# A change to a kernel

A Trainium2 kernel in Tile. Each change is traced through the code before it is run; then its result is given, and at the end why.

## The inputs

From the reference program:

~~~python
D_MODEL = 1024
BATCH = 1
SEQ = 1024
DEPTH = 1
HEAD_DIM = 64
CONV_CH = 256
CONV_WIDTH = 31
N_Q_HEADS = 12
N_KV_HEADS = 4
Q_PER_KV = N_Q_HEADS // N_KV_HEADS
NSA_WIDTH = N_Q_HEADS * HEAD_DIM
MIX_WIDTH = CONV_CH + NSA_WIDTH
KV_WIDTH = N_KV_HEADS * HEAD_DIM
CMP_LEN = 32
CMP_STRIDE = 16
CMP_HIDDEN = 256
SEL_BLOCK = 64
SEL_TOPK = 8
WINDOW = 512
Q_BLOCK = 64
N_BRANCH = 3
FORCED_BONUS = 1000.0
D_FF = -(-8 * D_MODEL // (3 * 256)) * 256
IN_COLS = 2 * CONV_CH + NSA_WIDTH + 6 * KV_WIDTH + N_BRANCH * N_Q_HEADS
EPS = 1e-6
kernel_name = "hymba_conformer_nsa_alibi_trunk"
_drawn_inputs = setup_inputs
def setup_inputs(seed: int = 0) -> dict:
    key = jax.random.key(seed)
    ks = jax.random.split(key, 20)
    f32 = jnp.float32
    def nrm(k, shape, scale):
        return jax.random.normal(k, shape, f32) * scale
    return {
        "x": nrm(ks[0], (BATCH, SEQ, D_MODEL), 1.0),
        "attn_norm": 1.0 + nrm(ks[1], (DEPTH, D_MODEL), 0.05),
        "w_in": nrm(ks[2], (DEPTH, D_MODEL, IN_COLS), D_MODEL ** -0.5),
        "conv_w": nrm(ks[3], (DEPTH, CONV_WIDTH, CONV_CH), CONV_WIDTH ** -0.5),
        "conv_b": nrm(ks[4], (DEPTH, CONV_CH), 0.01),
        "conv_ln_g": 1.0 + nrm(ks[5], (DEPTH, CONV_CH), 0.05),
        "conv_ln_b": nrm(ks[6], (DEPTH, CONV_CH), 0.01),
        "cmp_k_pe": nrm(ks[7], (DEPTH, CMP_LEN, HEAD_DIM), 0.1),
        "cmp_k_w1": nrm(ks[8], (DEPTH, CMP_LEN, HEAD_DIM, CMP_HIDDEN), (CMP_LEN * HEAD_DIM) ** -0.5),
        "cmp_k_w2": nrm(ks[9], (DEPTH, CMP_HIDDEN, HEAD_DIM), CMP_HIDDEN ** -0.5),
        "cmp_v_pe": nrm(ks[10], (DEPTH, CMP_LEN, HEAD_DIM), 0.1),
        "cmp_v_w1": nrm(ks[11], (DEPTH, CMP_LEN, HEAD_DIM, CMP_HIDDEN), (CMP_LEN * HEAD_DIM) ** -0.5),
        "cmp_v_w2": nrm(ks[12], (DEPTH, CMP_HIDDEN, HEAD_DIM), CMP_HIDDEN ** -0.5),
        "w_out": nrm(ks[13], (DEPTH, MIX_WIDTH, D_MODEL), MIX_WIDTH ** -0.5),
        "ffn_norm": 1.0 + nrm(ks[14], (DEPTH, D_MODEL), 0.05),
        "w_gate_up": nrm(ks[15], (DEPTH, D_MODEL, 2 * D_FF), D_MODEL ** -0.5),
        "w_down": nrm(ks[16], (DEPTH, D_FF, D_MODEL), D_FF ** -0.5),
        "final_norm": 1.0 + nrm(ks[17], (D_MODEL,), 0.05),
    }
def setup_inputs(seed=0):
    import zlib
    import numpy as np
    out = dict(_drawn_inputs(seed))
    spreads = {}
    factors = {'conv_b': 8.0,
     'conv_ln_g': 2.922,
     'conv_ln_b': 21.595,
     'cmp_k_pe': 38.743,
     'cmp_v_pe': 2.899}
    for name, (base, spread) in spreads.items():
        noise = np.random.default_rng([zlib.crc32(name.encode()), seed]).standard_normal(out[name].shape)
        drawn = base * np.exp(spread * noise) if base else spread * noise
        out[name] = jnp.asarray(drawn.astype(out[name].dtype))
    for name, factor in factors.items():
        out[name] = (out[name] * factor).astype(out[name].dtype)
    return out
~~~

## The kernel

This version passes the check below. Parts that the changes do not touch are left out, as marked.

~~~python
import itertools
import math
from contextlib import ExitStack, contextmanager
import numpy as np
import concourse.bass as bass
import concourse.tile as tile
from concourse import mybir
from concourse.masks import make_identity
from concourse._compat import with_exitstack
F32 = mybir.dt.float32
F32R = mybir.dt.float32r
AF = mybir.ActivationFunctionType
ALU = mybir.AluOpType
AX = mybir.AxisListType
PSUM = bass.MemoryType.PSUM
P = 128
T = 1024
DM = 1024
NT = T // P
KT = DM // P
CONV = 256
WIDTH = 31
HEADS = 12
GROUPS = 4
REP = HEADS // GROUPS
HD = 64
DFF = 2816
NF = DFF // P
EPS = 1e-6
SCALE = HD ** -0.5
BIG = 2.0 ** 96
BIG_C = 2.0 ** 104
CLAMP = 2.0 ** 90
FORCED = 1000.0
NEG = -1.0e30
C_Q = 2 * CONV
C_KC = C_Q + HEADS * HD
C_VC = C_KC + 256
C_KS = C_VC + 256
C_VS = C_KS + 256
C_KW = C_VS + 256
C_VW = C_KW + 256
C_G = C_VW + 256
WCH = 1096
def _slopes(n):
    def pow2(m):
        start = 2.0 ** (-8.0 / m)
        return [start ** (i + 1) for i in range(m)]
    c = 2 ** math.floor(math.log2(n))
    s = pow2(n) if c == n else pow2(c) + pow2(2 * c)[0::2][: n - c]
    return [float(v) for v in np.asarray(s, dtype=np.float32)]
SLOPES = _slopes(HEADS)
RATIO_B = 0.82
RATIO_C = 1.6
RATIO_D = 1.3
LEAD_C = 8.0
LEAD_D = -32.0
FIRST_B = 48
CMP_AT = (5, 8, 11, 14, 17, 20, 23, 25)
CMP_LAT = 3
CMP_PRE = 2
LEAD = 5.0
MIXLAT = 6.0
CMP_LAT2 = 2
TICK = 5.0
SLOW0 = 36
PACE_B = 4
ACCS = "zs"
# ... lines 69 to 71 left out
PACE_C = 0
CONV_LAG = 5.0
STAGE_GAPS = 5.0, 0.7, 10.0, 0.0
PIECES = 4
@with_exitstack
def tile_hymba(ctx: ExitStack, tc, x, attn_norm, w_in, conv_w, conv_b, conv_ln_g, conv_ln_b,
# ... lines 78 to 80 left out
    dve, act, pool, pe, sp = nc.vector, nc.scalar, nc.gpsimd, nc.tensor, nc.sync
    def open_pool(name, side):
        stack = ExitStack()
        return stack, stack.enter_context(tc.tile_pool(name=name, bufs=1, side=side, reuse_waits="tile"))
    cp = ctx.enter_context(tc.tile_pool(name="const", bufs=1, side="left"))
    wp = ctx.enter_context(tc.tile_pool(name="weights", bufs=3, side="left"))
    ps = ctx.enter_context(tc.tile_pool(name="psum", bufs=4, space=PSUM))
    BANKS = {"s": 2, "t": 3, "o": 1, "z": 2}
    ALL = "".join(c for k in range(3) for c in "stoz" if k < BANKS[c] and c != "z") + "zz"
    def bank(name, tag="z"):
        return ps.tile([P, 512], F32, tag=tag, name=name, bufs=BANKS[tag])
# ... lines 92 to 97 left out
    hot_d = tc.dram_tile([16, T], F32, name="hot_d")
    bias_d = tc.dram_tile([GROUPS, 16, 512], F32, name="bias_d")
    pc_d = tc.dram_tile([GROUPS, 4, P, 2 * REP * P], F32, name="pc_d")
    ident = cp.tile([P, P], F32, name="ident")
    make_identity(nc, ident)
    mhalf = cp.tile([P, 1], F32, name="mhalf")
    dve.memset(mhalf, -0.5)
    qsc = cp.tile([P, HEADS // 2], F32, name="qsc")
    for h in range(HEADS):
        pool.memset(qsc[(h % 2) * HD:(h % 2 + 1) * HD, h // 2:h // 2 + 1], -SCALE / SLOPES[h])
    slo = cp.tile([P, HEADS], F32, name="slo")
    for h in range(HEADS):
        pool.memset(slo[:, h:h + 1], SLOPES[h])
    gates = cp.tile([P, NT, 36], F32, name="gates")
    kc = cp.tile([P, GROUPS, 2, 64], F32R, name="kc")
    vcs = cp.tile([P, GROUPS, 2, HD], F32R, name="vcs")
    base = cp.tile([P, T + 384], F32, name="base")
    MM = 0.216
    def run(gen):
        for _ in gen:
            pass
    phase = [0, 0]
    lastpe = [None]
    def mm(*args, **kw):
        lastpe[0] = pe.matmul(*args, **kw)
    class Drive:
        def __init__(self):
            self.t, self.sides = 0.0, []
        def side(self, gen, at=0.0):
            self.sides.append([max(self.t, at), gen])
        def step(self, s):
            with tc.issue_after(lastpe[0].ins):
                d = next(s[1], None)
            if d is None:
                self.sides.remove(s)
            else:
                s[0] = self.t + d
        def run(self, main):
            for d in main:
                self.t += d
                for s in list(self.sides):
                    if s[0] <= self.t:
                        self.step(s)
        def rest(self):
            while self.sides:
                self.step(self.sides[0])
    def weave(main, fill, ratio, lead=0.0, slow=iter(())):
        due, tick = -lead, 0.0
        for d in main:
            due += d * (ratio[phase[0]] if isinstance(ratio, tuple) else ratio)
            while due > 0:
                d2 = next(fill, None)
                if d2 is None:
                    break
                if d2 < 0:
                    due = 0.0
                    break
                due -= d2
            if ("conv", "in") in done and phase[1] >= SLOW0:
                tick += d
                while tick > TICK:
                    tick -= TICK
                    next(slow, None)
    class Feed:
        def __init__(self, loads, depth=3):
            self.loads, self.out, self.n, self.depth = loads, [], 0, depth
        def ahead(self, upto):
            while len(self.out) < min(upto, len(self.loads)):
                self.out.append(self.loads[len(self.out)]())
        def get(self, held=0):
            self.n += 1
            self.ahead(self.n - held + self.depth - 1)
            return self.out[self.n - 1]
    turn = [0, ACCS]
    def acc_bank(name):
        turn[0] += 1
        return bank(name, turn[1][turn[0] % len(turn[1])])
    pace = []
    def load_w(parts, a, b, eng=pool):
        raw = wp.tile([P, WCH], F32, tag="raw", name="w_raw", bufs=2)
        hi = wp.tile([P, WCH], F32R, tag="whi", name="w_hi")
        lo = wp.tile([P, WCH], F32R, tag="wlo", name="w_lo")
# ... lines 180 to 184 left out
        for c, src in parts:
# ... lines 186 to 192 left out
    lastlo = [None]
    def split(hi, lo, src):
        pair = act.copy(hi, src), dve.tensor_sub(lo, src, hi.bitcast(F32))
        lastlo[0] = pair[1]
        return pair
    def norm_rows(dst, src, grow, p, tmp, aside=False):
        ss = p.tile([P, 1], F32, tag="ss", name="ss", bufs=4)
        act.activation(tmp, src, AF.Square, accum_out=ss)
        rs = p.tile([P, 1], F32, tag="rs", name="rs", bufs=4)
        dve.tensor_scalar(rs, ss, 1.0 / DM, EPS, op0=ALU.mult, op1=ALU.add)
        pool.tensor_tensor(rs, rs, mhalf, op=ALU.pow)
        if aside:
            act.mul(dst, src, rs)
            pool.tensor_mul(dst, dst, grow)
        else:
            dve.scalar_tensor_tensor(dst, src, rs, grow, op0=ALU.mult, op1=ALU.mult)
        return rs
    def transpose_tile(src, hhi, hlo, col, tag="t"):
        for jj in range(2):
            b = bank("tp", tag)
            for k in range(4):
                pe.transpose(b[:, k * P:(k + 1) * P], src[:, (jj * 4 + k) * P:(jj * 4 + k + 1) * P], ident)
            b3 = b.rearrange("p (k t) -> p k t", k=4)
            done = split(hhi[jj][:, :, col:col + P], hlo[jj][:, :, col:col + P], b3)
        return done
    py_stack, py = open_pool("conv", "left")
# ... lines 219 to 222 left out
    def a4(name):
        return pa.tile([P, DM], F32, tag="a4", name=name, bufs=3)
    def t3(shape, dt, name, bufs=3):
        return p1.tile(shape, dt, tag=name, name=name, bufs=bufs)
    def quarters(h, w):
        if h:
            return [pm.tile([P, 4, 512], F32R, tag=("act", "x1")[w], name="h1", bufs=2) for _ in range(2)]
        return [pa.tile([P, 4, 512], F32R, name=f"h0_{w}_{j}") for j in range(2)]
    hhi = [quarters(h, 0) for h in range(2)]
    hlo = [quarters(h, 1) for h in range(2)]
    def win_chunk(c0):
        return load_w([(0, w_in[0, :, c0:c0 + P])], KT, P)
    def value_loads(c0, g0, engs=(pool, pool)):
        return [lambda kh=kh: load_w([(0, w_in[0, kh * 512:(kh + 1) * 512, c0:c0 + 256]),
                                      (256, w_in[0, kh * 512:(kh + 1) * 512, C_G + g0:C_G + g0 + 18])], 4, 274, engs[kh])
                for kh in range(2)]
    def value_tile(ws, g0, dst, t, behind=False):
        hf = t // 4
# ... lines 241 to 252 left out
        vv = p1.tile([P, GROUPS, 2, HD], F32R, tag="vv", name="vv", bufs=2)
# ... lines 254 to 256 left out
    def value_gates(g0, hf):
        gt = gates[:, hf * 4:hf * 4 + 4, g0:g0 + 18]
        act.activation(gt, gt, AF.Exp, scale=-1.0)
        dve.tensor_scalar(gt, gt, 1.0, None, op0=ALU.add)
        dve.reciprocal(gt, gt)
    def values(feed, g0, dst, hf):
        ws = [feed.get(), feed.get(1)]
        for t in range(hf * 4, hf * 4 + 4):
            yield from value_tile(ws, g0, dst, t)
        value_gates(g0, hf)
    xts, head = [], []
    def x_load(t):
        if t in (4, 5):
            xts.append(p2.tile([P, DM], F32, tag="xt", name="xt", bufs=2))
        else:
            if t % 2 == 0:
                pair[:] = [pa.tile([P, 2, DM], F32, tag="xc", name="xt", bufs=2)]
            xts.append(pair[0][:, t % 2, :])
        sp.dma_start(xts[t], x[0, t * P:(t + 1) * P, :])
    def head_rows(t):
        ss = pa.tile([P, 1], F32, tag="ss", name="ss", bufs=4)
        act.activation(a4("junk"), xts[t], AF.Square, accum_out=ss)
        rs = pa.tile([P, 1], F32, tag="rs", name="rs", bufs=4)
        dve.tensor_scalar(rs, ss, 1.0 / DM, EPS, op0=ALU.mult, op1=ALU.add)
        pool.tensor_tensor(rs, rs, mhalf, op=ALU.pow)
        return rs
    def head_half(t, rs, jj):
        q = slice(jj * 512, (jj + 1) * 512)
        return dve.scalar_tensor_tensor(xts[t][:, q], xts[t][:, q], rs, gain[jj], op0=ALU.mult, op1=ALU.mult)
# ... lines 286 to 288 left out
    g1 = pa.tile([1, DM], F32, name="g1")
    sp.dma_start(g1, attn_norm)
    one = pa.tile([1, P], F32, name="one")
# ... lines 292 to 319 left out
    rows = a4("rows")[:, :P]
# ... lines 321 to 326 left out
    def late_rows():
        for t in range(4, 8):
            with tc.issue_after(rows_in[0].ins), tc.issue_after(rows_in[1].ins):
                late[:] = [norm_rows(xts[t], xts[t], grow, pa, a4("junk"))]
            yield 4.0
            transpose_tile(xts[t], hhi[1], hlo[1], (t % 4) * P)
# ... lines 333 to 340 left out
    cols = py.tile([P, P], F32, name="cols")
# ... lines 342 to 344 left out
    cb = p1.tile([P, NT, 64], F32, name="cb")
    ft = p1.tile([P, NT, 16], F32, name="ft")
    def tables(late, gap):
        pool.tensor_copy(cb[:, 0, 0:1], late)
        pool.iota(cb, pattern=[[P, NT], [-16, 64]], base=0, channel_multiplier=1,
                  allow_small_or_imprecise_dtypes=True)
        yield gap
        pool.tensor_scalar(cb, cb, -15.5, None, op0=ALU.add)
        pool.affine_select(cb, cb, pattern=[[P, NT], [-16, 64]], compare_op=ALU.is_ge, fill=BIG_C,
                           base=-31, channel_multiplier=1)
# ... lines 355 to 385 left out
    def gemm_t(o, wh, wl, hf):
        n = 0
        for k in range(KT):
            for a, b in ((wh, hhi), (wl, hhi), (wh, hlo)):
                mm(o, a[:, k, :], b[hf][k // 4][:, k % 4, :], start=n == 0, stop=n == 3 * KT - 1)
                n += 1
                yield MM
    def project_d(feed, dst, row, halves, scaled=False):
        wh, wl = feed.get()
        for hf in halves:
            o = acc_bank("zo")
            yield from gemm_t(o, wh, wl, hf)
            zh = p1.tile([P, 512], F32R, tag="zh", name="zh", bufs=2)
            zl = p1.tile([P, 512], F32R, tag="zl", name="zl", bufs=2)
# ... lines 400 to 407 left out
    def compress_in(feed, pe_col, out):
        ws = [feed.get(), feed.get(1)]
        xh = pa.tile([P, 8, GROUPS, 68], F32R, tag="xc", name="xh", bufs=2)
        xl = pa.tile([P, 8, GROUPS, 68], F32R, tag="xc", name="xl", bufs=2)
# ... lines 412 to 415 left out
        for hf in range(2):
# ... lines 417 to 428 left out
    def silu(u, th):
        act.activation(th, u, AF.Tanh)
        dve.scalar_tensor_tensor(u, th, 1.0, u, op0=ALU.add, op1=ALU.mult)
    def compress(xh, xl, feed, w2, tag, out):
        hs = [bank("h0", tag), bank("h1", tag)]
        n = 0
        for jc in range(4):
            wh, wl = feed.get()
            if jc == 1:
                w2r = pa.tile([P, 2, HD], F32, tag="w2r", name="w2r")
# ... lines 439 to 447 left out
        ah = pa.tile([P, 2, 256], F32R, tag="ah", name="ah")
        al = pa.tile([P, 2, 256], F32R, tag="al", name="al")
        for ht in range(2):
            bc = pa.tile([P, 1], F32, tag="bc", name="bc", bufs=2)
            dve.tensor_scalar(bc, hs[ht][:, 64:65], 0.5, None, op0=ALU.mult)
            af, th = [pa.tile([P, 256], F32, tag="af", name="af", bufs=2) for _ in range(2)]
# ... lines 454 to 459 left out
        w2h = pa.tile([P, 2, P], F32R, tag="w2h", name="w2h")
        w2l = pa.tile([P, 2, P], F32R, tag="w2l", name="w2l")
# ... lines 462 to 464 left out
    def compress_k(ah, al, w2h, w2l):
        o = bank("kc", "o")
        n = 0
        for ht in range(2):
            for a, b in ((w2h, ah), (w2l, ah), (w2h, al)):
                pe.matmul(o[:, :256], a[:, ht, :], b[:, ht, :], start=n == 0, stop=n == 5)
                n += 1
        split(kc[:, :, 0, :], kc[:, :, 1, :], o[:, :256].rearrange("p (g n) -> p g n", g=GROUPS))
    def compress_v(ah, al, w2h, w2l):
        o = bank("vc", "o")
        dup = pa.tile([P, 2, 2, GROUPS, 2, 64], F32R, tag="xc", name="dup", bufs=2)
# ... lines 476 to 488 left out
    tail = py.tile([P, 2, 30], F32, name="tail")
    pool.memset(tail, 0.0)
    def conv_loads():
        return [lambda c=c: win_chunk(c) for ct in range(2) for c in (CONV + ct * P, ct * P)]
    def conv_in(feed, hf, wide=False):
        y = py.tile([P, 2, 30 + 512], F32, tag="y", name="y")
        pool.tensor_copy(y[:, :, 0:30], tail)
        for ct in range(2):
# ... lines 497 to 501 left out
            sg = p1.tile([P, 512], F32, tag="zh", name="sg", bufs=2)
# ... lines 503 to 508 left out
    def conv_taps(hf):
        y = ys[hf]
        accs = [py.tile([P, 512], F32, tag="cacc", name="cacc", bufs=2) for _ in range(2)]
        for ct in range(2):
# ... lines 513 to 516 left out
            for w0 in range(1, WIDTH, 2):
                c2 = cols[:, 2 * w0 + ct:2 * w0 + ct + 3]
                if pace:
                    c2 = py.tile([P, 3], F32, tag="c2", name="c2", bufs=4)
# ... lines 521 to 526 left out
        for _ in range(3):
# ... lines 528 to 530 left out
    def conv_tail(hf):
        accs = conv_accs[hf]
        for q4 in range(4):
# ... lines 534 to 537 left out
            st = py.tile([P, 6], F32, tag="st", name="st", bufs=2)
            dve.bn_stats(st, b[:, :256])
            mv = py.tile([P, 2], F32, tag="mv", name="mv", bufs=2)
            dve.bn_aggr(mv, st)
            rs = py.tile([P, 1], F32, tag="crs", name="crs", bufs=2)
            dve.tensor_scalar(rs, mv[:, 1:2], EPS, None, op0=ALU.add)
            pool.tensor_tensor(rs, rs, mhalf, op=ALU.pow)
            cn = py.tile([P, 256], F32, tag="cn", name="cn", bufs=2)
# ... lines 546 to 552 left out
            cf, th = [py.tile([P, 2, P], F32, tag="cn", name="cf", bufs=2) for _ in range(2)]
# ... lines 554 to 557 left out
            m2 = [py.tile([P, 2, P], F32R, tag=f"m{i}", name="m2") for i in range(2)]
# ... lines 559 to 563 left out
    done = set()
    def cmp_stage(g, qt):
# ... lines 566 to 582 left out
        m = p1.tile([P, 6], F32, tag="cm", name="cm", bufs=3)
        dve.tensor_reduce(m, s, axis=AX.X, op=ALU.min)
        dve.tensor_scalar(m, m, CLAMP, None, op0=ALU.min)
        bm = p1.tile([P, 6], F32, tag="bm", name="bm", bufs=3)
        dve.tensor_tensor(bm.rearrange("p (i r) -> p i r", r=REP), m.rearrange("p (i r) -> p i r", r=REP),
                          slo[:, g * REP:(g + 1) * REP].unsqueeze(1).to_broadcast([P, 2, REP]), op=ALU.mult)
        l = p1.tile([P, 6], F32, tag="cl", name="cl", bufs=3)
# ... lines 590 to 594 left out
        pool.tensor_tensor(s, s, l.unsqueeze(2).to_broadcast([P, 6, 64]), op=ALU.mult)
# ... lines 596 to 602 left out
        for v in range(3):
            pe.transpose(pt[:, v * P:(v + 1) * P], pg[:, 2 * v:2 * v + 2, :], ident)
        yield 0.33
        pt3 = pt[:, :384].rearrange("p (v q) -> p v q", q=P)
        for e in range(2):
            src = pt3[e * 64:(e + 1) * 64]
            act.copy(pct[0:64, :, e, :], src)
            dve.tensor_sub(pct[64:128, :, e, :], src, pct[0:64, :, e, :].bitcast(F32))
        sp.dma_start(pc_d[g, qt], pct.bitcast(F32).rearrange("p v e q -> p (v e q)"))
        done.add(("pc", g, qt))
        if qt < 2:
            return
        im = p1.tile([P, 2, 64], F32, tag="im", name="im", bufs=2)
        pool.tensor_tensor(im, s4[:, :, 0, :], s4[:, :, 1, :], op=ALU.add)
        pool.tensor_tensor(im, im, s4[:, :, 2, :], op=ALU.add)
        ib = p1.tile([P, 2, 16], F32, tag="ib", name="ib", bufs=2)
# ... lines 619 to 622 left out
        us = p1.tile([P, 2, 16], F32, tag="us", name="us", bufs=4)
        for il in range(2):
            mx = p1.tile([P, 8], F32, tag="mx", name="mx", bufs=2)
            dve.max(mx, ib[:, il, :])
            dve.match_replace(us[:, il, :], mx, ib[:, il, :], 4.0 * NEG)
        dve.tensor_tensor(us, us, ib, op=ALU.is_equal)
        chosen[g].append(us)
        if qt == 3:
            yield None
            ut = bank("ut", "t")
            for v in range(4):
                pe.transpose(ut[0:16, v * P:(v + 1) * P], chosen[g][v // 2][:, v % 2, :], ident)
            bt = p1.tile([16, 512], F32, tag="bt", name="bt")
            yield 0.43
            dve.tensor_scalar(bt, ut[0:16, :], BIG, None, op0=ALU.mult)
            sp.dma_start(bias_d[g], bt)
            done.add(("bias", g))
    chosen = [[] for _ in range(GROUPS)]
    def attention(p, bufs, extra, ratio):
        parts = ((0, 1, 2, 3), (4, 5, 6, 7))
        steps = [(part, g, i, br) for part in range(2) for g in range(GROUPS) for i in parts[part] for br in (1, 0)]
        kt, vt, q2s, pcts, prs, accs, both = {}, {}, {}, {}, {}, {}, {}
        def size(st):
            i = st[2]
            return i + 1 if st[3] == 0 else min(i + 1, 5)
        def load_pair(g, i):
            q2 = p.tile([P, REP, 2 * P], F32R, tag="q", name="q2", bufs=bufs["q"])
            for w in range(2):
                sp.dma_start(q2[w * 64:(w + 1) * 64].bitcast(F32),
                             q_d[w, g * 192:(g + 1) * 192, i * P:(i + 2) * P].rearrange("(r d) t -> d r t", d=HD))
            for j in range(2):
                q2s[g, i + j] = [[q2[:, r, j * P:(j + 1) * P]] * 2 for r in range(REP)]
        def load(st):
            part, g, i, br = st
            hf = i // 4
            ns = parts[part][-1] + 1
            if i == parts[part][0]:
                assert not hf or (("kv", g // 2) in done and ("v", g // 2) in done)
                src = (ks_d, kw_d)[br]
                kk = p.tile([P, 2, T], F32R, tag=f"k{br}", name="kt", bufs=bufs["k"])[:, :, :ns * P]
                kf = kk.bitcast(F32)
                sl = src[:, g * 64:(g + 1) * 64, :ns * P].rearrange("w d t -> d w t")
                sp.dma_start(kf[0:64], sl)
                if br == 1 or not hf:
                    sp.dma_start(kf[64:128], sl)
                else:
                    sp.dma_start(kf[64:128, 0, :], sl[:, 0, :])
                    sp.dma_start(kf[64:80, 1, :], hot_d)
                kt[part, g, br] = kk
                vv = p.tile([P, NT, P], F32R, tag=f"v{br}", name="vt", bufs=bufs["v"])[:, :ns, :]
                sp.dma_start(vv.bitcast(F32), (vs_d, vw_d)[br][:ns * P, g, :].rearrange("(k p) d -> p k d", p=P))
                vt[part, g, br] = vv
            if br == 1 and not hf:
                if g == 0 and i == 0:
                    load_pair(g, 0)
                elif i == 1:
                    load_pair(g, 2)
                elif i == 3 and g + 1 < GROUPS:
                    load_pair(g + 1, 0)
            elif br == 1:
                cols_i = slice(i * P, (i + 1) * P)
                q2 = p.tile([P, 2, REP, P], F32R, tag="q", name="q2", bufs=bufs["q"])
                qf = q2.bitcast(F32)
                qs = [q_d[w, g * 192:(g + 1) * 192, cols_i].rearrange("(r d) t -> d r t", d=HD) for w in range(2)]
                sp.dma_start(qf[0:64, 0], qs[0])
                sp.dma_start(qf[64:128, 0], qs[1])
                sp.dma_start(qf[0:64, 1], qs[0])
                assert ("bias", g) in done
                il = i - 4
                sp.dma_start(qf[64:80, 1], bias_d[g, :, il * P:(il + 1) * P].unsqueeze(1).to_broadcast([16, REP, P]))
                q2s[g, i] = [[q2[:, w, r, :] for w in range(2)] for r in range(REP)]
        def load_pct(st):
            part, g, i, br = st
            assert ("pc", g, i // 2) in done
            pct = p.tile([P, REP * P], F32R, tag="pct2", name="pct", bufs=2)
            sp.dma_start(pct.bitcast(F32), pc_d[g, i // 2, :, (i % 2) * REP * P:(i % 2 + 1) * REP * P])
            pcts[g, i] = pct
        def scores(st, r):
            part, g, i, br = st
            hf = i // 4
            if r == 0:
# ... lines 704 to 706 left out
            n = nk * P
            cut = {5: 384, 7: 384}.get(nk, 512)
            edges = [0, n] if n <= 512 else [0, cut, n]
            if r == 0:
                prs[st] = [p.tile([P, REP], F32, tag="l3", name="l3", bufs=26)]
            l3 = prs[st][0]
            q2, kk_ = q2s[g, i][r], kt[part, g, br]
            if hf:
                pr = p.tile([P, T], F32, tag="pr", name="pr", bufs=bufs["pr"])
            else:
                if br == 1:
                    both[g, i, r] = p.tile([P, T], F32, tag="pr", name="pr", bufs=bufs["pr"])
                pr = both[g, i, r][:, (1 - br) * 512:(2 - br) * 512]
            m = 3.0e38
            dur = 0.0
            for a, e in zip(edges, edges[1:]):
                s = bank("s", "s")
                sv = s[:, :e - a]
                kk = slice(k0 * P + a, k0 * P + e)
                pe.matmul(sv, q2[0], kk_[:, 0, kk], start=True, stop=False)
                if br == 0 and hf:
                    pe.matmul(sv, q2[1][0:80], kk_[0:80, 1, kk], start=False, stop=True)
                else:
                    pe.matmul(sv, q2[0], kk_[:, 1, kk], start=False, stop=True)
                dur += 2 * max(0.107, (e - a) / 2400.0)
                mn = p.tile([P, 1], F32, tag="m", name="m", bufs=16)
                t0 = T if br and nk == 5 and a == 0 else T - n + a
                dve.tensor_tensor_reduce(pr[:, a:e], sv, base[:, t0:t0 + e - a], SLOPES[g * REP + r], m,
                                         ALU.add, ALU.min, mn)
# ... lines 736 to 747 left out
        def transposed(st, kk):
            pt = bank("pt", "t")
            for r in range(REP):
                pe.transpose(pt[:, r * P:(r + 1) * P], prs[st][1 + r][:, kk * P:(kk + 1) * P], ident)
            ph = p.tile([P, REP * P], F32R, tag="ph", name="ph", bufs=bufs["ph"])
            pl = p.tile([P, REP * P], F32R, tag="pl", name="pl", bufs=bufs["ph"])
            split(ph, pl, pt[:, :384])
            return ph, pl
        def product(st, kk, ph, pl):
# ... lines 757 to 768 left out
            if last:
                ou = p.tile([P, 384], F32, tag="ou", name="ou")
                act.copy(ou[64:128, :], o[64:128, :384])
                dve.tensor_tensor(ou[0:64, :], o[0:64, :384], ou[64:128, :], op=ALU.add)
                oh = p.tile([P, 384], F32R, tag="oh", name="oh")
# ... lines 774 to 781 left out
        LAG = 2
        room = bufs["pr"] // REP
        def fits(n, want):
            used = sum(1 if st[2] >= 4 else 0.5 for st in steps[max(n, 0):want + 1])
            return math.ceil(used) <= room
# ... lines 787 to 822 left out
    def q_load(m):
        return lambda: win_chunk(C_Q + m * P)
    def kv_loads():
        return [lambda c=c, m=m: win_chunk(c + m * P) for m in range(2) for c in (C_KW, C_KS)]
    def kv_project(feed, hf):
        for m in range(2):
            for dst in (kw_d, ks_d):
                yield from project_d(feed, dst, m * P, (hf,))
    def stages_in(g):
        for qt in range(2):
            gaps = iter(STAGE_GAPS)
            for _ in cmp_stage(g, qt):
                yield next(gaps)
    def taps_in(n):
        taps = conv_taps(0)
        while True:
            with tc.issue_after(lastlo[0].ins):
                if next(taps, None) is None:
                    return
            yield n
    def in_turn(main, others, part):
        others = iter(others)
        for n, d in enumerate(main):
            yield d
            if n % part == part - 1:
                yield from next(others, ())
        for o in others:
            yield from o
    def w1_loads(w1):
        w1f = w1[0].rearrange("l d h -> (l d) h")
        return [lambda jc=jc: load_w([(0, w1f[jc * 512:(jc + 1) * 512, :])], 4, 256) for jc in range(4)]
    def mixed_in(a, b):
        return [ld for pair in itertools.zip_longest(a, b) for ld in pair if ld]
# ... lines 856 to 916 left out
    def ask(k, s):
        def go():
            while k and k not in done:
                next(fill)
            return next(s, None)
        return go
    def go_on(s):
        return lambda: next(s, None)
    def rest(s):
        def go():
            next(s, None)
            return sum(s, 0.0)
        return go
    stages = [(g, qt) for g in range(GROUPS) for qt in (2, 3)]
    extra = {}
    for (g, qt), at in zip(stages, CMP_AT):
# ... lines 933 to 936 left out
    SETS = ((0, 1, 2, 3), (4, 5, 6, 7))
    x1s, h2, pools, acts = {}, {}, {}, {}
    def out_loads():
        return [lambda kq=kq, ch=ch, c=c: load_w(
            [(0, w_out[0, (kq * 4 + 2 * c) * P:(kq * 4 + 2 * c + 2) * P, ch * 512:(ch + 1) * 512])], 2, 512)
            for kq in range(2) for ch in range(2) for c in range(2)]
    def out_loads_k(p):
        pairs = []
        def load(kt, ch):
            if kt % 2 == 0:
                if kt % 4 == 0:
                    pair = p.tile([P, 2, 512], F32, tag="uraw", name="o_raw")
# ... lines 949 to 954 left out
            hi = p.tile([P, 512], F32R, tag="ohi", name="o_hi", bufs=2)
            lo = p.tile([P, 512], F32R, tag="olo", name="o_lo", bufs=2)
# ... lines 957 to 962 left out
    def ffn_loads(fp):
        return ([lambda c=c: load_w([(0, w_gate_up[0, :, c:c + P])], KT, P)
                 for f in (2 * fp, 2 * fp + 1) for c in (f * P, DFF + f * P)]
                + [lambda f=f: load_w([(0, w_down[0, f * P:(f + 1) * P, :])], 1, DM) for f in (2 * fp, 2 * fp + 1)])
    def set_in(si, p):
        acts[si] = p
        pairs = [p.tile([P, 2, DM], F32, tag="x1", name="x1", bufs=2) for _ in range(2)]
        x1s[si] = [pairs[j // 2][:, j % 2, :] for j in range(4)]
    def x_in(si, ch):
        h = slice(ch * 512, (ch + 1) * 512)
        for t, x1 in zip(SETS[si], x1s[si]):
            sp.dma_start(x1[:, h], x[0, t * P:(t + 1) * P, h])
    def set_norm(si, p):
        pools[si] = p
        h2[si] = [[p.tile([P, 4, 512], F32R, tag=f"h2{w}", name="h2", bufs=2) for _ in range(2)] for w in range(2)]
    def mixed(si, kq):
        return ("conv", si) in done and all(("mix", g, i) in done for g in range((2, GROUPS)[kq]) for i in SETS[si])
    def mix_in(si, kq, p, tag="act", tokens=True):
        assert mixed(si, kq)
        t0, n = SETS[si][0] * P, len(SETS[si]) * P
        mix = [p.tile([P, 4, n], F32R, tag=tag, name="mix", bufs=2) for _ in range(2)]
        src = [mix_d[w, kq * 512:(kq + 1) * 512, t0:t0 + n].rearrange("(k p) t -> p k t", p=P) for w in range(2)]
        for a, b in ((0, 1), (1, 2), (2, 4)):
            for w in range(2):
                if tokens:
                    sp.dma_start(mix[w][:, :, a * P:b * P].bitcast(F32), src[w][:, :, a * P:b * P])
                else:
                    sp.dma_start(mix[w][:, a:b, :].bitcast(F32), src[w][:, a:b, :])
        return mix
    def out_proj(feed, si, tags, mix, ch):
        ws = [feed.get(), feed.get(1)]
        for t, x1 in enumerate(x1s[si]):
            o = bank("wo", tags[t % len(tags)])
            n = 0
            for k in range(4):
                wh, wl = ws[k // 2]
                for a, b in ((0, wh), (0, wl), (1, wh)):
                    pe.matmul(o, mix[a][:, k, t * P:(t + 1) * P], b[:, k % 2, :], start=n == 0, stop=n == 11)
                    n += 1
                    yield MM
            xs = x1[:, ch * 512:(ch + 1) * 512]
            dve.tensor_tensor(xs, o, xs, op=ALU.add)
    def out_proj_k(feed, si, tags):
        for kq in (1, 0):
            mix = mix_in(si, kq, acts[si], tokens=False)
            feed.ahead(feed.n + 2)
            if kq == 1:
                x_in(si, 0)
                x_in(si, 1)
            yield 0.0 if kq == 1 else MIXLAT
            for ch in range(2):
                os = [bank("wo", tags[t % len(tags)]) for t in range(len(x1s[si]))]
                for k in range(4):
                    wh, wl = feed.get()
                    for t, o in enumerate(os):
                        for n, (a, b) in enumerate(((0, wh), (0, wl), (1, wh))):
                            pe.matmul(o, mix[a][:, k, t * P:(t + 1) * P], b, start=k == 0 and n == 0,
                                      stop=k == 3 and n == 2)
                            yield MM
                for o, x1 in zip(os, x1s[si]):
                    xs = x1[:, ch * 512:(ch + 1) * 512]
                    dve.tensor_tensor(xs, o, xs, op=ALU.add)
    def load_row(row, vec):
        sp.dma_start(row, vec.partition_broadcast(P))
    def norm_space(p):
        a, b = [p.tile([P, 2, DM], F32, tag="act", name="rows", bufs=2) for _ in range(2)]
        return a[:, 0, :], (a[:, 1, :], b[:, 0, :], b[:, 1, :])
    normed = []
    def ffn_norm_in(si, tag, grow=None):
        row, xns = norm_space(acts[si])
        if grow is None:
            grow = row
            load_row(grow, ffn_norm[0])
        for t, x1 in enumerate(x1s[si]):
            xn = xns[t % 3]
            norm_rows(xn, x1, grow, pools[si], xn, si == 1)
            yield 4.0
            normed[:] = transpose_tile(xn, h2[si][0], h2[si][1], t * P, tag)
            yield 0.9
    banks, splits = [0], []
    def next_bank(name, tags):
        banks[0] += 1
        return bank(name, tags[banks[0] % len(tags)])
    def act_split(aw, f2, af):
        splits[:] = split(aw[:, 0, f2, :], aw[:, 1, f2, :], af)
    def up_part(feed, sets, tags, aws):
        for f2 in range(2):
            gu = {si: [] for si in sets}
            for s in range(2):
                wh, wl = feed.get()
                for si in sets:
                    o = next_bank("gu", tags)
                    gu[si].append(o)
                    n = 0
                    for k in range(KT):
                        for w, h in ((wh, 0), (wl, 0), (wh, 1)):
                            pe.matmul(o, w[:, k, :], h2[si][h][k // 4][:, k % 4, :], start=n == 0,
                                      stop=n == 3 * KT - 1)
                            n += 1
                            yield MM
            for si in sets:
                af = pools[si].tile([P, 512], F32, tag="af", name="af", bufs=1 + si)
                act.activation(af, gu[si][0], AF.Silu)
                dve.tensor_tensor(af, gu[si][1], af, op=ALU.mult)
                act_split(aws[si], f2, af)
    adds = []
    def down_part(wd, sets, tags, aws, end=False):
        for si in sets:
            for t, x1 in enumerate(x1s[si]):
                cuts = [0, 512, DM]
                if end and SETS[si][t] == NT - 1:
                    cuts = [0, 512, 768, DM]
                parts = [slice(c, c2) for c, c2 in zip(cuts, cuts[1:])]
                for ch, h in enumerate(parts):
                    o = next_bank("dn", tags)[:, :h.stop - h.start]
                    n = 0
                    for k in range(2):
                        wh, wl = wd[k]
                        for a, b in ((0, wh), (0, wl), (1, wh)):
                            pe.matmul(o, aws[si][:, a, k, t * P:(t + 1) * P], b[:, 0, h], start=n == 0, stop=n == 5)
                            n += 1
                            yield MM
                    added = dve.tensor_tensor(x1[:, h], o, x1[:, h], op=ALU.add)
                    adds.append(added)
                    if end:
                        norm_out(si, t, ch, parts, added)
    def down_lead(wd, si, aws):
        def product(o, k, t, ch):
            wh, wl = wd[k]
            for n, (a, b) in enumerate(((0, wh), (0, wl), (1, wh))):
                pe.matmul(o, aws[si][:, a, k, t * P:(t + 1) * P], b[:, 0, ch * 512:(ch + 1) * 512],
                          start=k == 0 and n == 0, stop=k == 1 and n == 2)
                yield MM
        sums = [(t, ch) for t in range(len(x1s[si])) for ch in range(2)]
        for group in (sums[:6], sums[6:7], sums[7:]):
            os = [next_bank("dn", ALL) for _ in group]
            for k in range(2):
                for o, (t, ch) in zip(os, group):
                    yield from product(o, k, t, ch)
                    if k == 1:
                        xs = x1s[si][t][:, ch * 512:(ch + 1) * 512]
                        dve.tensor_tensor(xs, o, xs, op=ALU.add)
    def new_aws(sets):
        return {si: acts[si].tile([P, 2, 2, 512], F32R, tag="act", name="aw", bufs=2) for si in sets}
    def ffn(feed, sets, tags):
        aws = new_aws(sets)
        yield from up_part(feed, sets, tags, aws)
        yield 3.0
        wd = [feed.get(), feed.get(1)]
        yield from down_part(wd, sets, tags, aws)
    def half(si, w, kh, th):
        return h2[si][w][kh][:, :, th * 256:(th + 1) * 256]
    def wino_terms(si, tmps):
        def val(w, kh, th):
            return half(si, w, kh, th).bitcast(F32)
        t3, t1, t2, t4 = [tmp[:, i, :].rearrange("p (k t) -> p k t", k=4) for tmp in tmps for i in range(2)]
        def less(dst, src, kh, th):
            dve.tensor_sub(dst, src, val(0, kh, th))
            dve.tensor_sub(dst, dst, val(1, kh, th))
        def from_(dst, kh, th, src, behind):
            for b, op in zip(behind, (0, 1)):
                with tc.issue_after(b.ins):
                    if op == 0:
                        dve.tensor_sub(dst, val(0, kh, th), src)
                    else:
                        dve.tensor_tensor(dst, dst, val(1, kh, th), op=ALU.add)
        dve.tensor_tensor(t3, val(0, 0, 1), val(1, 0, 1), op=ALU.add)
        less(t1, t3, 0, 0)
        a = adds[-8:]
        from_(t2, 1, 1, t1, (a[1], a[3]))
        from_(t3, 1, 1, t3, (a[5], a[7]))
        from_(t4, 1, 0, t2, (a[7], a[7]))
        return t1, t2, t3, t4
    def wino_split(si, p, sums):
        def term(src):
            h, l = [p.tile([P, 4, 256], F32R, tag="term", name="term", bufs=8) for _ in range(2)]
            split(h, l, src)
            return h, l
        t1, t2, t3, t4 = [term(src) for src in sums]
        b11, b21, b22 = [tuple(half(si, w, kh, th) for w in range(2)) for kh, th in ((0, 0), (1, 0), (1, 1))]
        return b11, t1, t2, b21, t3, b22, t4
    def cut(p, src, tag, n):
        h, l = [p.tile([P, src.shape[1], P], F32R, tag=tag + w, name="w_" + tag, bufs=n) for w in ("h", "l")]
        splits[:] = act.copy(h, src), dve.tensor_sub(l, src, h.bitcast(F32))
        return h, l
    def wino_raw(f, g, u):
        for r, c in ((g, f * P), (u, DFF + f * P)):
            sp.dma_start(r, w_gate_up[0, :, c:c + P].rearrange("(k p) c -> p k c", p=P))
        return g, u
    def wino_sums(raw, uraw, q):
        a11, a12, a21, a22 = raw[:, 0:4, :], raw[:, 4:8, :], uraw[:, 0:4, :], uraw[:, 4:8, :]
        def total(tag, op, a, b):
            s = q.tile([P, 4, P], F32, tag=tag, name="sum", bufs=2)
            dve.tensor_tensor(s, a, b, op=op)
            return s
        s1 = total("ohi", ALU.add, a21, a22)
        yield s1
        s2 = total("olo", ALU.subtract, s1, a11)
        yield s2
        yield total("ohi", ALU.subtract, a11, a21)
        yield total("olo", ALU.subtract, a12, s2)
    def wino_load(f, p, q, raws=None, sums=None):
        if raws is None:
            raw = wp.tile([P, WCH], F32, tag="raw", name="g_raw", bufs=2)[:, :KT * P]
            raws = wino_raw(f, raw.rearrange("p (k c) -> p k c", k=KT),
                            (p, pd)[f % 2 == 0].tile([P, KT, P], F32, tag="uraw", name="u_raw"))
# ... lines 1169 to 1178 left out
    def some(gen, n):
        for _ in range(n):
            if next(gen, None) is None:
                return
    def wino_up(ws, terms, aw, f2, down, p, tags, between):
        y, z, a = [next_bank(n, tags)[:, :256] for n in ("yy", "zz", "aa")]
        c22 = p.tile([P, 256], F32, tag="c", name="c22", bufs=2)
        def product(m, o, fresh):
            wh, wl = ws[m]
            hh, hl = terms[m]
            n = 0
            for k in range(4):
                for w, h in ((wh, hh), (wl, hh), (wh, hl)):
                    pe.matmul(o, w[:, k, :], h[:, k, :], start=fresh and n == 0, stop=n == 11,
                              skip_group_check=not fresh)
                    n += 1
        af = pd.tile([P, 512], F32, tag="af", name="af", bufs=2)
# ... lines 1196 to 1217 left out
    def issue_after(those):
        with ExitStack() as stack:
            for that in those:
                stack.enter_context(tc.issue_after(that.ins))
            yield
    def wino_ffn(fps, p, terms, ahead, down, behind):
        loads = [lambda f=2 * fp + f2: wino_load(f, p, pd) for fp in fps for f2 in range(2)][1:]
        def down_load(f, own):
            if own:
                return load_w([(0, w_down[0, f * P:(f + 1) * P, :])], 1, DM, dve)
            raw = wp.tile([P, WCH], F32, tag="raw", name="d_raw", bufs=2)[:, :DM]
            sp.dma_start(raw, w_down[0, f * P:(f + 1) * P, :])
            return [x.rearrange("p (o k) c -> p o (k c)", o=1)
                    for x in cut(p, raw.rearrange("p (k c) -> p k c", c=P), "g", 2)]
# ... lines 1232 to 1249 left out
    def norm_out(si, t, ch, parts, added):
        if "grow" not in last:
            last["grow"] = last["p"].tile([P, DM], F32, tag="term", name="grow", bufs=8)
            load_row(last["grow"], final_norm)
        p, x1, tt, half = last["p"], x1s[si][t], SETS[si][t], parts[ch]
        end, final, grow = tt >= NT - 2, tt == NT - 1, last["grow"]
        if ch == 0:
            last["xn"] = p.tile([P, DM], F32, tag="term", name="xo", bufs=8)
            last["sq"] = p.tile([P, DM], F32, tag="term", name="sq", bufs=8) if end else last["xn"]
            last["ss"] = [p.tile([P, 1], F32, tag="fs", name="fs", bufs=8) for _ in parts]
        xn, ss = last["xn"], last["ss"]
        sq = act.activation(last["sq"][:, half], x1[:, half], AF.Square, accum_out=ss[ch])
        def by_act(x_, r_, h):
            act.mul(x_[:, h], x_[:, h], r_)
        def by_dve(x_, from_, r_, h):
            dve.scalar_tensor_tensor(x_[:, h], from_[:, h], r_, grow[:, h], op0=ALU.mult, op1=ALU.mult)
        def store(t0, x_, h, by=sp):
            by.dma_start(out[0, t0 * P:(t0 + 1) * P, h], x_[:, h])
        def scale_of(ss0, ss1):
            rs = p.tile([P, 1], F32, tag="rs", name="rs", bufs=4)
            mean = dve.scalar_tensor_tensor(rs, ss1, 1.0 / DM, ss0, op0=ALU.mult, op1=ALU.add)
            pool.tensor_tensor(rs, rs, mhalf, op=ALU.pow)
            return rs, mean
# ... lines 1273 to 1298 left out
        else:
            rs, _ = scale_of(ss[0], ss[ch])
            act.mul(xn[:, lo], x1[:, lo], rs)
            pool.tensor_mul(xn[:, lo], xn[:, lo], grow[:, lo])
        store(tt, xn, lo, act if final else sp)
        by_dve(xn, x1, rs, hi)
        store(tt, xn, hi)
    last = {}
    feed = Feed(out_loads() + [ld for fp in range(NF // 2) for ld in ffn_loads(fp)])
    FT = ["z"]
    def fill_all():
        yield from fill_b()
        while not mixed(0, 0):
            yield -1.0
        mix = mix_in(0, 0, pm)
# ... lines 1314 to 1317 left out
        yield from out_proj(feed, 0, "z", mix, 0)
        while not mixed(0, 1):
            yield -1.0
        p1_stack.close()
# ... lines 1322 to 1325 left out
        for ch in range(2):
# ... lines 1327 to 1333 left out
    def ahead_of_form():
        assert not out_left
        early["raws"] = wino_raw(2, base[:, :KT * P].rearrange("p (k c) -> p k c", k=KT),
                                 pd.tile([P, KT, P], F32, tag="uraw", name="u_raw"))
        early["terms"] = wino_terms(1, [acts[1].tile([P, 2, DM], F32, tag="act", name="terms", bufs=2)
                                        for _ in range(2)])
        with issue_after(normed):
            early["sums"] = list(wino_sums(*early["raws"], pd))
    early, out_left = {}, [1]
    def second(p):
        set_in(1, p)
        set_norm(1, p)
        grow = py.tile([P, 2, 542], F32, tag="y", name="grow").rearrange("p a b -> p (a b)")[:, :DM]
        load_row(grow, ffn_norm[0])
        yield from out_proj_k(Feed(out_loads_k(p), 2), 1, ALL[:6])
        yield from ffn_norm_in(1, "t", grow)
        out_left.clear()
    BUFS = dict(k=1, v=1, q=2, pr=9, ph=3)
    def conv_rest():
        yield from conv_taps(1)
        yield from conv_tail(1)
    fill, slow = fill_all(), conv_rest()
    with ExitStack():
# ... lines 1357 to 1359 left out
        run(slow)
        pc_stack.close()
        pd_stack, pd = open_pool("pd", "right")
        weave(second(pd), fill, RATIO_D, LEAD_D)
        feed.loads += ffn_loads(0)
        FT[:] = ALL
        run(fill)
    last["p3"].close()
    p5_stack, last["p"] = open_pool("p5", "right")
    terms = wino_split(1, last["p"], early["terms"])
    two = acts[0].tile([P, 2, DM], F32, tag="act", name="rows", bufs=2)
    load_row(two[:, 0, :], final_norm)
    for t, x1 in enumerate(x1s[0]):
        norm_rows(x1, x1, two[:, 0, :], pools[1], two[:, 1, :])
        gone = sp.dma_start(out[0, t * P:(t + 1) * P, :], x1)
    aws = new_aws((1,))
    ups = up_part(feed, (1,), ALL, aws)
    some(ups, 3 * KT)
    pm_stack.close()
    py_stack.close()
# ... lines 1380 to 1383 left out
    with issue_after([gone]):
        ahead = [wino_load(2, p4, pd, early["raws"], early["sums"])]
    wd = [feed.get(), feed.get(1)]
    with tc.manual_schedule(engines={mybir.EngineType.PE}):
        down = down_part(wd, (1,), ALL, aws)
        wino_ffn(range(1, NF // 2), p4, terms, ahead, down, behind)
    p4_stack.close()
    p5_stack.close()
    pd_stack.close()
_INS = ['x', 'attn_norm', 'w_in', 'conv_w', 'conv_b', 'conv_ln_g', 'conv_ln_b',
        'cmp_k_pe', 'cmp_k_w1', 'cmp_k_w2', 'cmp_v_pe', 'cmp_v_w1', 'cmp_v_w2',
        'w_out', 'ffn_norm', 'w_gate_up', 'w_down', 'final_norm']
_OUTS = [((1, 1024, 1024), 'float32')]
def kernel(**inputs):
    import numpy as _np
    import concourse.bacc as _bacc
    import concourse.tile as _tile
    from concourse import mybir as _mybir
    from concourse.bass_utils import run_bass_kernel_spmd as _run
    nc = _bacc.Bacc("TRN2", target_bir_lowering=False, num_devices=1)
    arrays, args = {}, []
    for name in _INS:
        a = _np.ascontiguousarray(inputs[name])
        arrays[f"in_{name}_dram"] = a
        args.append(nc.dram_tensor(f"in_{name}_dram", a.shape, _mybir.dt.from_np(a.dtype), kind="ExternalInput").ap())
    for i, (shape, dtype) in enumerate(_OUTS):
        dt = _mybir.dt.from_np(_np.dtype(dtype))
        args.append(nc.dram_tensor(f"out_{i}_dram", shape, dt, kind="ExternalOutput").ap())
    with _tile.TileContext(nc, schedule_with_timeline_sim=True) as tc:
        tile_hymba(tc, *args)
    r = _run(nc, [arrays], core_ids=[0])
# ... lines 1415 to 1417 left out
~~~

## The check

Each version is built for the chip and then run in the instruction-level simulator with its race detector on. The run must end, and the outputs must be finite and agree with the reference within bounds. A version can fail by a data race, a semaphore race, a deadlock, NaN or inf, wrong values, a read of memory that it has not written, or a refusal by the build. The simulator fills memory that was never written with NaN and refuses most reads of bytes that still belong to an earlier tile. Tile gives a tile its slot at its first write; tiles of one tag take their slots in the order in which the code first writes them, while other ready work may be reordered; a deadlock over slots is found when the kernel is built. The race detector takes semaphore waits and drains, with what follows from them, as order. Queue order serves between TensorE's matmuls and transposes, except in the row-tile case below; on another engine it does not order a compute instruction's write after an earlier compute instruction's read, whatever the distance. It also counts as data races, when nothing orders them, two engines on one PSUM bank and 32-partition quadrant, reads included; two matmuls from different row tiles of one tiling mode into one bank and quadrant; and two Pool instructions in which different Q7 cores both read or both write the same 16 partitions, the cores being counted from each operand's start partition. A wait on an engine's compute instruction covers its earlier compute instructions. Most reads of SBUF or PSUM bytes last written under another tensor's name are refused, padding included.

## Change 1, to the kernel above

~~~diff
--- before.py
+++ after.py
@@ -1045,7 +1045,46 @@
         return bank(name, tags[banks[0] % len(tags)])
     def act_split(aw, f2, af):
         splits[:] = split(aw[:, 0, f2, :], aw[:, 1, f2, :], af)
+    LOWER, UPPER = slice(0, HD), slice(HD, P)
+    def row_tiles(outs, pairs, n):
+        for sweep in range(2):
+            for m in range(n):
+                for o, rows in ((sweep, LOWER), (1 - sweep, UPPER)):
+                    a, b = pairs[o](m)
+                    done = pe.matmul(outs[o], a[rows], b[rows], start=m == 0 and sweep == 0, stop=m == n - 1 and sweep == 1,
+                                     skip_group_check=True)
+                    if sweep == 1 and m == 0 and rows is LOWER:
+                        tc.add_manual_dep(done.ins, swept.ins.name, mybir.DependencyInfo(
+                            mybir.DependencyClass.Sync, mybir.DependencyReason.DATA), reason="sweep")
+                yield MM
+            swept = done
+    def up_rows(feed, si, tags, aws):
+        for f2 in range(2):
+            ws = [feed.get(), feed.get(1)]
+            gu = [next_bank("gu", tags) for _ in range(2)]
+            def operands(s, m):
+                k, c = divmod(m, 3)
+                return ws[s][c == 1][:, k, :], h2[si][c == 2][k // 4][:, k % 4, :]
+            yield from row_tiles(gu, [lambda m, s=s: operands(s, m) for s in range(2)], 3 * KT)
+            af = pools[si].tile([P, 512], F32, tag="af", name="af", bufs=1 + si)
+            act.activation(af, gu[0], AF.Silu)
+            dve.tensor_tensor(af, gu[1], af, op=ALU.mult)
+            act_split(aws[si], f2, af)
+    def down_rows(wd, si, tags, aws):
+        for t, x1 in enumerate(x1s[si]):
+            os = [next_bank("dn", tags) for _ in range(2)]
+            def operands(ch, m):
+                k, c = divmod(m, 3)
+                return aws[si][:, c == 2, k, t * P:(t + 1) * P], wd[k][c == 1][:, 0, ch * 512:(ch + 1) * 512]
+            yield from row_tiles(os, [lambda m, ch=ch: operands(ch, m) for ch in range(2)], 6)
+            for ch, o in enumerate(os):
+                h = slice(ch * 512, (ch + 1) * 512)
+                adds.append(dve.tensor_tensor(x1[:, h], o, x1[:, h], op=ALU.add))
+    in_rows = []
     def up_part(feed, sets, tags, aws):
+        if in_rows and sets == (0,):
+            yield from up_rows(feed, 0, tags, aws)
+            return
         for f2 in range(2):
             gu = {si: [] for si in sets}
             for s in range(2):
@@ -1067,6 +1106,9 @@
                 act_split(aws[si], f2, af)
     adds = []
     def down_part(wd, sets, tags, aws, end=False):
+        if in_rows and sets == (0,):
+            yield from down_rows(wd, 0, tags, aws)
+            return
         for si in sets:
             for t, x1 in enumerate(x1s[si]):
                 cuts = [0, 512, DM]
@@ -1363,6 +1405,7 @@
         weave(second(pd), fill, RATIO_D, LEAD_D)
         feed.loads += ffn_loads(0)
         FT[:] = ALL
+        in_rows.append(True)
         run(fill)
     last["p3"].close()
     p5_stack, last["p"] = open_pool("p5", "right")
~~~

### Trace

1. The diff, hunk by hunk.
 - Hunk 1 adds `row_tiles`, which makes 64-row matmuls into two PSUM banks, with one manual edge between the sweeps.
 - It also adds `up_rows` (weights from `feed`, `h2[0]`, tag `af`, two banks per `f2`), `down_rows` (`aws[0]`, `wd`, two banks per token tile, `x1`, `adds`) and the list `in_rows`. `up_part` branches when `sets == (0,)`.
 - Hunk 2 makes `down_part` branch the same way.
 - Hunk 3 appends to `in_rows` after the last `weave`, before `run(fill)`.

2. Names and Python. `swept` is read only under `sweep == 1`, after `swept = done` at the end of sweep 0. `adds` is assigned below `down_rows` but before any call. `operands` is redefined per trip, and its generator is finished before the next definition. `LOWER` is one slice object, so `rows is LOWER` holds on the first pair entry only. These close.

3. Operand legality. `a[rows]` takes partitions 0-63 or 64-127 of an SBUF F32R tile, and both operands use the same slice. The starts are 0 and 64, which the Trainium skill's TensorE page admits for row positions. In `up_rows`, lhsT is [64, 128], rhs is [64, 512] and the output is [128, 512], one bank. In `down_rows` the shapes match. Legal.

4. Arithmetic of `up_rows`, with n = 24.
 - m=0 gives k=0, c=0: wh and h2 hi. m=1 gives wl and hi. m=2 gives wh and h2 lo.
 - m=12 gives k=4, so `h2[..][1][:, 0, :]`. m=23 gives k=7, c=2.
 - Output 0 takes rows 0-63 in sweep 0 and 64-127 in sweep 1. Output 1 takes the opposite order.
 - Every product appears once, with the same three hi/lo terms as before. In `down_rows`, n=6 gives k=0,1 and the same terms.

5. Start flags. Output 0 starts with sweep 0 LOWER m=0, output 1 with sweep 0 UPPER m=0. Each start clears its own bank across four quadrants. The sweep 1 matmuls have start False and add. The two outputs are separate tiles, so neither start clears the other's bits.

6. Feed slots. Could `feed.get(1)` reuse a held weight slot?
 - Take n=1 first: `ahead(3)` loads chunks 1, 2 and 3 into the three slots. `get(1)` makes n=2 and calls `ahead(3)`, so nothing new is loaded.
 - The next `f2` makes n=3 and calls `ahead(5)`. Chunks 4 and 5 take the slots of 1 and 2, whose readers are already written.
 - Then n=5 for the down weights behaves alike. No cycle arises here.

7. Banks. The counts s2, t3, o1, z2 make `ALL` = "stosttzz", eight banks in all.
 - A pair takes two adjacent letters, wrap included, and never "oo". Pairs tt and zz have distinct slots. With "z" alone there are still two slots.
 - First writes come in code order: outs[0], then outs[1]. A reused bank waits for its earlier ACT or DVE reader. No slot deadlock follows.

8. Readers. `act.activation(af, gu[0])` waits on the last writer of gu[0], UPPER m=23. `dve.tensor_tensor` waits on gu[1]'s last writer, LOWER m=23. Each bank has its own tile, so no engine reads a bank still being accumulated. `down_rows` likewise reads after both sweeps and writes disjoint halves of `x1`. It appends eight adds in the old t, ch order, so `adds[-8:]` keeps its meaning. The calls inside `fill_all` are left out.

9. Within sweep 0, LOWER writes only outs[0] and UPPER only outs[1]. These are different banks, so the row tiles may overlap. Between calls a bank changes hands only through a reader's wait. Closed.

10. The sweep boundary, outs[1]. The last sweep 0 writer is UPPER m=23 (row tile 64) and the first sweep 1 writer is LOWER m=0 (row tile 0), in the same bank and quadrants. The Trainium skill's PSUM page says different row tiles may not access one bank at the same time and leaves this to software. The edge `tc.add_manual_dep(done.ins, swept.ins.name, ... DependencyClass.Sync` ties LOWER m=0 to `swept`, that very UPPER m=23. Since the instruction's edge names the earlier one, it reads as a semaphore wait. This bank is ordered.

11. The sweep boundary, outs[0]. The last sweep 0 writer is LOWER m=23 and the first sweep 1 writer is UPPER m=0, again two row tiles in one bank. `rows is LOWER` excludes UPPER m=0 from the manual edge. Is it covered anyway? If it is issued after LOWER m=0, then yes: the queue passes that wait first, and a wait on UPPER m=23 covers the earlier LOWER m=23.

12. What keeps UPPER m=0 behind LOWER m=0 in the final order? They write different banks and share no tensor that either writes, so no data edge joins them. There is no `issue_after` between them. `tc.manual_schedule` for PE is opened only around the final `wino_ffn`, after `run(fill)` has written these matmuls, so here the PE order is the scheduler's choice.

13. The readiness of the two on the boundary trip.
 - LOWER m=0 needs the completion of UPPER m=23 through a Sync edge.
 - UPPER m=0 needs only queue order after LOWER m=23 of the same bank, and its operands are long loaded.
 - With `schedule_with_timeline_sim=True`, UPPER m=0 can be ready while LOWER m=0 is still held by the matmul's drain. It may then be placed first, with UPPER m=1 and later ones behind it.
 - In that order UPPER m=0 writes outs[0] with no wait after LOWER m=23, which is one instruction pair earlier and may be in flight. Queue order does not serve across row tiles.

14. The same shape repeats in `down_rows`: n=6, sweep 0 ends with LOWER m=5 on os[0], and sweep 1 opens with an unguarded UPPER m=0 on os[0]. There are four calls per FFN pair there and two in `up_rows`, so many boundaries have the opening. Accumulated values would still be right in a simulator that executes the queue in order, so the conflict would show as a race rather than as wrong numbers.

15. Weighing. Indices, flags, slots, weights and readers close. The one ordering that rests on code position alone is UPPER m=0 behind the guarded LOWER m=0. If the builder keeps written order at equal readiness, the single wait covers both banks and the version passes. The timeline scheduler has a reason to move the unguarded one forward, and nothing printed forbids it. The forecast is a PSUM conflict between row tiles at a sweep boundary, possible rather than certain.

Verdict before the run: it fails with a data race (chance of passing: 42 in 100).

### Result

The version failed with a data race.

~~~text
PsumBankConflict: PSUM bank conflict (core 0): PE WRITE(dn_12467) and the earlier PE WRITE(dn_12467) both use PSUM bank 7, partitions 0-31, and nothing orders them: the earlier instruction is PE instruction #5533 and engine PE is only synchronized with PE instructions through #5497. PSUM collision: two Tensor Engine matmuls from different row tiles (stationary operands at SBUF partitions 64 and 0, tiling mode 64x128) write the same PSUM bank quadrant (partitions 0-127 and 0-127) without ordering. The PE array runs different row tiles of one tiling mode concurrently; on trn2 this is NRT error 1004 (PSUM_COLLISION) at 4 or more fp32 columns per matmul and silently wrong sums at 1-2 columns.
Prior Instruction I-12479 :  PE Matmult out=[dt.float32@dn_12467_set:[[512, 128], [1, 512]]] in=[dt.float32r@w_hi_12405_set+70656:[[1096, 64], [1, 512]], dt.float32r@aw_12224_set+132608:[[2048, 64], [1, 128]]] start_tensor_calc=False stop_tensor_calc=False tile_size=(64, 128) tile_position=(64, 0) 
Current Instruction I-12480 :  PE Matmult out=[dt.float32@dn_12467_set:[[512, 128], [1, 512]]] in=[dt.float32r@w_hi_12350_set+512:[[1096, 64], [1, 512]], dt.float32r@aw_12224_set:[[2048, 64], [1, 128]]] start_tensor_calc=False stop_tensor_calc=False tile_size=(64, 128) tile_position=(0, 0) 
~~~

## Trying a fix

Both matmuls write `dn_12467`. I-12479 has position (64, 0); its `aw` offset 132608 is 64 rows of 2048 plus 1536, hence `m=5`, and 70656 is 64 rows of 1096 plus 512, hence the second output: the last sweep 0 write. I-12480 has position (0, 0) and offsets 0 and 512: LOWER `m=0` of sweep 1. That is the very pair that `tc.add_manual_dep` was to order; PE is synchronized only through #5497, not #5533, so the edge gave no semaphore wait between two TensorE instructions. The cause is handing each bank to the other row tile at the sweep boundary, in `down_rows` and `up_rows` alike. Each row tile needs its own PSUM tile, the halves being added after evacuation; that also removes the unguarded UPPER hand-over.

~~~diff
--- before.py
+++ after.py
@@ -1048,19 +1048,15 @@
     LOWER, UPPER = slice(0, HD), slice(HD, P)
     def row_tiles(outs, pairs, n):
-        for sweep in range(2):
+        for o, pair in enumerate(pairs):
             for m in range(n):
-                for o, rows in ((sweep, LOWER), (1 - sweep, UPPER)):
-                    a, b = pairs[o](m)
-                    done = pe.matmul(outs[o], a[rows], b[rows], start=m == 0 and sweep == 0, stop=m == n - 1 and sweep == 1,
-                                     skip_group_check=True)
-                    if sweep == 1 and m == 0 and rows is LOWER:
-                        tc.add_manual_dep(done.ins, swept.ins.name, mybir.DependencyInfo(
-                            mybir.DependencyClass.Sync, mybir.DependencyReason.DATA), reason="sweep")
+                a, b = pair(m)
+                for dst, rows in zip(outs[2 * o:2 * o + 2], (LOWER, UPPER)):
+                    pe.matmul(dst, a[rows], b[rows], start=m == 0, stop=m == n - 1,
+                              skip_group_check=True)
                 yield MM
-            swept = done
     def up_rows(feed, si, tags, aws):
         for f2 in range(2):
             ws = [feed.get(), feed.get(1)]
-            gu = [next_bank("gu", tags) for _ in range(2)]
+            gu = [next_bank("gu", tags) for _ in range(4)]
             def operands(s, m):
                 k, c = divmod(m, 3)
@@ -1068,17 +1064,22 @@
             yield from row_tiles(gu, [lambda m, s=s: operands(s, m) for s in range(2)], 3 * KT)
             af = pools[si].tile([P, 512], F32, tag="af", name="af", bufs=1 + si)
-            act.activation(af, gu[0], AF.Silu)
-            dve.tensor_tensor(af, gu[1], af, op=ALU.mult)
+            for s in range(2):
+                act.copy(af, gu[2 * s])
+                dve.tensor_tensor(gu[2 * s + 1], gu[2 * s + 1], af, op=ALU.add)
+            act.activation(af, gu[1], AF.Silu)
+            dve.tensor_tensor(af, gu[3], af, op=ALU.mult)
             act_split(aws[si], f2, af)
     def down_rows(wd, si, tags, aws):
         for t, x1 in enumerate(x1s[si]):
-            os = [next_bank("dn", tags) for _ in range(2)]
+            os = [next_bank("dn", tags) for _ in range(4)]
             def operands(ch, m):
                 k, c = divmod(m, 3)
                 return aws[si][:, c == 2, k, t * P:(t + 1) * P], wd[k][c == 1][:, 0, ch * 512:(ch + 1) * 512]
             yield from row_tiles(os, [lambda m, ch=ch: operands(ch, m) for ch in range(2)], 6)
-            for ch, o in enumerate(os):
+            for ch in range(2):
                 h = slice(ch * 512, (ch + 1) * 512)
-                adds.append(dve.tensor_tensor(x1[:, h], o, x1[:, h], op=ALU.add))
+                for o in os[2 * ch:2 * ch + 2]:
+                    added = dve.tensor_tensor(x1[:, h], o, x1[:, h], op=ALU.add)
+                adds.append(added)
     in_rows = []
     def up_part(feed, sets, tags, aws):
~~~

Each bank now sees one row tile until its ScalarE or VectorE reader has finished, so a reused slot carries a real cross-engine wait. Any four neighbours in `ALL` have distinct slots, `af` serves as the only scratch, and every VectorE add takes one PSUM input. `adds` keeps eight entries. The risk is the tag argument in the left-out lines of `fill_all`: a fixed "z" would give only two slots. The bank counter also reaches the final part at another offset. Chance of passing: 82 in 100.

The patched version passed the check.

The run confirms that one PSUM tile per row tile, with the halves added afterwards, closes the fault; the patched version was not run on a chip. It is a cure: LOWER and UPPER may still overlap. It gives up the two sweeps and the pair of banks, for four banks plus extra copies and adds. "Another offset" rests on left-out lines: 12 more banks per FFN pair shift the place in `ALL` only for an odd number of pairs.

## Why change 1 failed

The deciding rule is in the Trainium skill's PSUM page: different row tiles may not access one bank at the same time, and software must order them. Tile adds nothing beyond queue order between two TensorE accesses to one bank of one tile. A chip would be harmed too: the page measured error 1004 at 4 or more fp32 columns, and these matmuls write 512. Before the change, 128-row matmuls left no row tiles to collide.

The trace in hindsight. The outcome was reached by a wrong cause: the trace blamed a reordered UPPER m=0 on outs[0], while the message names the guarded pair on `os[1]`. Steps 11 to 14 chose the boundary and row-tile rule correctly, but not the pair that the message reports; the pair on `os[0]` had no wait either.
- Step 10, "This bank is ordered": false. I-12479 and I-12480 are that pair, and unordered.
- Step 11, "the queue passes that wait first": false here, as no such wait took effect.
- Step 13, "needs the completion of UPPER m=23 through a Sync edge": its `down_rows` twin, m=5, had no such wait.
- Step 15, "The one ordering that rests on code position alone is UPPER m=0": false; the guarded pair rested on queue order too.
- Step 15, "the single wait covers both banks": false; even written order fails.

Steps 10 to 13 guessed builder behaviour. Whether UPPER m=0 was ever moved stays open; the patched version removes both hand-overs, so its pass does not tell.

To carry over. When a change splits matmuls into row tiles that hand one PSUM bank and quadrant to each other, check that a real completion wait separates them; a manual Sync edge between two TensorE instructions did not supply one here.
